# A change to a kernel

A Trainium2 kernel in Tile. Each change is traced through the code before it is run; then its result is given, and at the end why.

## The inputs

From the reference program:

~~~python
D_MODEL = 1024
BATCH = 1
SEQ = 512
DEPTH = 2
GRID_W = 64
CTX_LEN = 256
N_Q_HEADS = 8
N_KV_HEADS = 2
GQA_GROUP = N_Q_HEADS // N_KV_HEADS
HEAD_DIM = 128
ATTN_WIDTH = N_Q_HEADS * HEAD_DIM
KV_WIDTH = N_KV_HEADS * HEAD_DIM
ROPE_THETA = 10000.0
ROPE_FREQS = HEAD_DIM // 4
Q_BLOCK = 128
ATTN_SCALE = 1.0 / math.sqrt(HEAD_DIM)
GMLP_WIDTH = D_MODEL
GMLP_GROUPS = 4
GMLP_GROUP_DIM = GMLP_WIDTH // GMLP_GROUPS
CHUNK = 128
CONV_WIDTH = D_MODEL
CONV_KERNEL = 31
CONV_PAD = CONV_KERNEL // 2
N_BRANCHES = 3
D_FF = 4 * D_MODEL
EPS = 1e-6
Q_OFF = 0
K_OFF = Q_OFF + ATTN_WIDTH
V_OFF = K_OFF + KV_WIDTH
GU_OFF = V_OFF + KV_WIDTH
GV_OFF = GU_OFF + GMLP_WIDTH
CG_OFF = GV_OFF + GMLP_WIDTH
GATE_OFF = CG_OFF + 2 * CONV_WIDTH
IN_COLS = GATE_OFF + N_BRANCHES * D_MODEL
DEPTH_2 = 1
HEAD_DIM_2 = 64
GDN_HEADS = 6
GDN_CONV = 4
GDN_CHUNK = 64
GDN_WIDTH = GDN_HEADS * HEAD_DIM_2
NSA_HEADS = 6
NSA_KV_HEADS = 2
NSA_GROUP = NSA_HEADS // NSA_KV_HEADS
CMP_LEN = 32
WINDOW = 512
def setup_inputs(seed=0):
    out = dict(first_inputs(seed))
    for name, value in second_inputs(seed + 1).items():
        if name != "x":
            out[name + "_2"] = value
    return out
def setup_inputs(seed=0):
    import zlib
    import numpy as np
    out = dict(_drawn_inputs(seed))
    spreads = {}
    factors = {'ctx': 4.208,
     'q_norm_g': 8.0,
     'k_norm_g': 8.0,
     'conv_b': 7.147,
     'conv_norm_b': 8.0,
     'norm_mix_2': 5.479,
     'gdn_norm_2': 8.0,
     'nsa_q_norm_2': 8.0,
     'nsa_k_norm_2': 8.0,
     'cmp_pos_2': 6.276,
     'norm_ffn_2': 4.411}
    for name, (base, spread) in spreads.items():
        noise = np.random.default_rng([zlib.crc32(name.encode()), seed]).standard_normal(out[name].shape)
        drawn = base * np.exp(spread * noise) if base else spread * noise
        out[name] = __import__('jax').numpy.asarray(drawn.astype(out[name].dtype))
    for name, factor in factors.items():
        out[name] = (out[name] * factor).astype(out[name].dtype)
    return out
~~~

## The kernel

This version passes the check below. Parts that the changes do not touch are left out, as marked.

~~~python
import math
from contextlib import ExitStack
import numpy as np
import concourse.bass as bass
import concourse.tile as tile
from concourse import mybir
F32 = mybir.dt.float32
F32R = mybir.dt.float32r
AF = mybir.ActivationFunctionType
ALU = mybir.AluOpType
AX = mybir.AxisListType.X
PSUM = bass.MemoryType.PSUM
# ... lines 13 to 15 left out
KT = 8
S = 512
NCTX = 256
EPS = 1e-6
CW = 256
Q0, K0, V0, GU0, GV0, CG0, CG1, GA0, GG0, GC0 = (
    0, 1024, 1280, 1536, 2560, 3584, 4608, 5632, 6656, 7680)
PC_MIXPRE, PC_MIXPOST, PC_FFPRE, PC_FFPOST, PC_CB, PC_CNG, PC_CNB, PC_GN = range(0, 64, 8)
# ... lines 24 to 28 left out
K2_N = sum(math.prod(w) for _, w in K2)
class FM:
    def __init__(self, b, n, T, dt, name, new=None):
        self.b, self.n, self.T, self.dt, self.name = b, n, T, dt, name
        self.new = new or b.t
        self.per = S // T
        self.tiles = {}
    def k(self, i):
        t = i // self.per
        if t not in self.tiles:
            self.tiles[t] = self.new(f"{self.name}{t}", self.dt)
        o = (i % self.per) * self.T
        return self.tiles[t][:, o:o + self.T]
class Cols:
    def __init__(self, fm, c0, c1):
        self.fm, self.c0, self.c1, self.T = fm, c0, c1, c1 - c0
    def k(self, i):
        return self.fm.k(i)[:, self.c0:self.c1]
class Tiles:
    def __init__(self, tiles):
        self.tiles, self.T = tiles, S
# ... lines 50 to 55 stand in the diff
        self.T = T
        self.parts = [FM(b, n, 256, dt, f"{name}{i}", new) for i in range(T // 256)]
    def cut(self, c0, c1):
        return [(self.parts[a // 256], a, a + 256) for a in range(c0, c1, 256)]
class Stream:
    def __init__(self, name, T, ctx):
        self.name, self.T, self.nt, self.ctx = name, T, T // P, ctx
        self.halves = HALVES if T == S else ((0, T),)
def advance(g, n=1):
    for _ in range(n):
# ... lines 66 to 73 left out
class Builder:
    def __init__(self, es, tc, I):
        self.tc, self.nc, self.I = tc, tc.nc, I
# ... lines 77 to 80 left out
        self.wp = ent(tc.tile_pool(name="wp", bufs=2))
        self.sp = ent(tc.tile_pool(name="sp", bufs=4))
        self.tp = ent(tc.tile_pool(name="tp", bufs=NB["t"]))
        self.dp = ent(tc.tile_pool(name="dp", bufs=1, space=DRAM))
# ... lines 85 to 88 left out
    def nm(self, name):
        self.uid += 1
        return f"{name}_{self.uid}"
# ... lines 92 to 95 left out
    def n(self, name, T=S, dt=F32):
        return self.sp.tile([P, S], dt, tag="n", bufs=NB["n"], name=self.nm(name))[:, 0:T]
    def e(self, name, T=S, dt=F32):
        return self.sp.tile([P, S], dt, tag="e", bufs=NB["e"], name=self.nm(name))[:, 0:T]
    def psum(self, name="g"):
        return self.ps.tile([P, 512], F32, tag="g", bufs=4, name=self.nm(name))
# ... lines 102 to 104 left out
        return self.ps.tile([P, 1024], F32, tag="s2", bufs=2, name=self.nm(name))
    def small(self, n, name="sm"):
        return self.sp.tile([P, 24], F32, tag="sm", bufs=NB["sm"], name=self.nm(name))[:, 0:n]
    def tick(self, w=1.0):
        if self.in_bg:
            return
        self.bg_acc += self.bg_rate * w
        while self.bg and self.bg_acc >= 1.0:
            self.bg_acc -= 1.0
            self.run_bg()
    def run_bg(self):
        self.in_bg = True
        self.bg.pop(0)()
        self.in_bg = False
    def flush_bg(self):
# ... lines 120 to 135 stand in the diff
        return run
    def wload(self, ap, n=KT * P):
        nc = self.nc
        raw = self.wp.tile([P, KT * P], F32, tag="wr", bufs=NB["wr"], name=self.nm("wr"))[:, 0:n]
        nc.sync.dma_start(raw, ap)
        hi = self.wp.tile([P, KT * P], F32R, tag="wh", bufs=NB["wh"], name=self.nm("wh"))[:, 0:n]
        lo = self.wp.tile([P, KT * P], F32R, tag="wl", bufs=NB["wl"], name=self.nm("wl"))[:, 0:n]
        nc.scalar.copy(hi, raw)
        self.wcount += 1
        eng = nc.gpsimd if self.pool_share and self.wcount % self.pool_share == 0 else nc.vector
        eng.tensor_tensor(lo, raw, hi.bitcast(F32), ALU.subtract)
        return hi, lo
    def wload_t(self, ap):
        nc, r = self.nc, []
        raw = self.wp.tile([P, KT * P], F32, tag="wr", bufs=NB["wr"], name=self.nm("wr"))
        nc.sync.dma_start(raw, ap)
        for u in range(2):
            hi, lo = self.t("wth", F32R), self.t("wtl", F32R)
            self.split(raw[:, u * S:(u + 1) * S], hi, lo)
            r += [[w[:, k * P:(k + 1) * P] for w in (hi, lo)] for k in range(4)]
# ... lines 156 to 158 left out
        mm(ps, a[0], b[0], start=start, stop=False)
        mm(ps, a[0], b[1], start=False, stop=False)
        mm(ps, a[1], b[0], start=False, stop=stop)
    def gemm(self, ps, W, act, n=P, ks=range(KT), first=0, last=KT - 1):
        for k in ks:
            w = W[k] if len(W) == KT else [w[:, k * n:(k + 1) * n] for w in W]
            self.mm3(ps, w, [x.k(k) for x in act], k == first, k == last)
    def wload_tok(self, ap):
        r = []
        for u in range(2):
            W = self.wload(ap[u])
# ... lines 170 to 174 left out
    def split(self, src, hi, lo):
        self.nc.scalar.copy(hi, src)
        self.nc.vector.tensor_sub(lo, src, hi.bitcast(F32))
    def colsum(self, acc, T, ps=None):
        nc, nt = self.nc, T // P
        ps = self.psum2("cs") if ps is None else ps
# ... lines 181 to 183 left out
        nc.vector.tensor_reduce(ss, ps[:, :T].rearrange("p (a b) -> p a b", b=P), AX, ALU.add)
        return ss
    def rsqrt(self, ss, n, scale, post=None, rows=P):
        nc = self.nc
        v = self.small(n)[0:rows]
        nc.vector.tensor_scalar(v, ss, scale, EPS, op0=ALU.mult, op1=ALU.add)
        r = self.small(n)[0:rows]
        nc.gpsimd.tensor_tensor(r, v, self.mhalf[0:rows].to_broadcast([rows, n]), ALU.pow)
        if post is not None:
            r2 = self.small(n)[0:rows]
            nc.vector.tensor_scalar(r2, r, post, None, op0=ALU.mult)
            return r2
        return r
    def bcast(self, col, T, ps=None):
        ps = self.psum2("bc") if ps is None else ps
        for j in range(T // P):
            self.nc.tensor.transpose(ps[:, j * P:(j + 1) * P],
                                     col[:, j:j + 1].to_broadcast([P, P]), self.ident)
        return ps[:, :T]
    def add_sq(self, acc, src, k, tile, eng=None):
        nc = self.nc
        if k == 0:
            nc.scalar.activation(acc, src, AF.Square)
        else:
            sq = tile("sq", acc.shape[1])
            nc.scalar.activation(sq, src, AF.Square)
# ... lines 210 to 216 stand in the diff
            nc.vector.tensor_mul(u, x.k(k), bc)
            f = self.n("f", T)
            if B is None:
                nc.scalar.activation(hi.k(k), u, AF.Copy, scale=A[:, k:k + 1])
                nc.gpsimd.tensor_scalar(f, u, A[:, k:k + 1], 1.0, op0=ALU.mult, op1=ALU.mult)
# ... lines 222 to 228 stand in the diff
        x = FM(self, KT, T, F32, name)
        per = S // T
        for k in range(0, KT, per):
            x.k(k)
            self.nc.sync.dma_start(x.tiles[k // per], dram[:, k * T:(k + per) * T])
        return x
    def load_half(self, x, dram, i):
        T = dram.shape[1] // KT
        src = dram.rearrange("p (k t) -> p k t", t=T)
# ... lines 238 to 241 left out
    def store_half(self, x, dram, i):
        T = dram.shape[1] // KT
        dst = dram.rearrange("p (k t) -> p k t", t=T)
        for k, t in x.tiles.items():
            self.nc.sync.dma_start(dst[:, 2 * k:2 * k + 2, i * 256:i * 256 + 256],
                                   t.rearrange("p (k t) -> p k t", t=256))
    def store_x(self, x, dram):
        for i, t in x.tiles.items():
            self.nc.sync.dma_start(dram[:, i * S:(i + 1) * S], t)
    def setup(self):
        nc, I = self.nc, self.I
# ... lines 253 to 259 left out
    def setup_layers(self, pool):
        nc, I = self.nc, self.I
# ... lines 262 to 264 left out
        sc = pool.tile([P, 2 * KT], F32, name="scc")
        nc.scalar.activation(sc, self.cc, AF.Silu)
        self.st = pool.tile([P, KT, 32], F32, name="adast")
        nc.vector.memset(self.st, 0.0)
        nc.vector.tensor_copy(self.st[:, :, 0:2], sc.rearrange("p (k v) -> p k v", v=2))
# ... lines 270 to 276 left out
        nc, I, pool = self.nc, self.I, self.lp
# ... lines 278 to 282 left out
        nc, I, pool = self.nc, self.I, self.xp
# ... lines 284 to 290 left out
    def ada_jobs(self, l, c0, c1):
        nc = self.nc
        jobs = []
        v = {}
        def chunk(c, g):
            if g == 0:
                v[c] = self.psum("ada")[:, 0:CW]
            raw = self.wp.tile([P, KT * P], F32, tag="wr", bufs=NB["wr"], name=self.nm("wr"))
            nc.sync.dma_start(raw, self.I["ada_w"][l, c, g])
            for u in range(2):
                for h in range(2):
                    r = slice(64 * u + 32 * h, 64 * u + 32 * h + 32)
                    nc.tensor.matmul(v[c][r], self.st[:, 2 * g + u, :], raw[:, (2 * u + h) * CW:(2 * u + h + 1) * CW],
                                     start=(g == 0), stop=(g == 3))
        def row(c):
            r = self.lp.tile([P, CW], F32, tag="adarow", bufs=2, name=self.nm("adarow"))
            nc.vector.tensor_copy(r, v[c])
            v[c] = r
        def end(c):
            ps = self.psum("adat")[:, 0:CW]
            for b in range(2):
                nc.tensor.transpose(ps[:, b * P:(b + 1) * P], v[c][:, b * P:(b + 1) * P], self.ident)
            pv = ps.rearrange("p (b u h x) -> p h b u x", b=2, u=2, h=2)
            pc = self.pcol[l][:, PC_ADAB + 4 * c:PC_ADAB + 4 * c + 4]
            for x in range(2):
                dst = self.mod[l][:, c, x, :]
                for h in range(2):
                    nc.vector.tensor_reduce(dst[:, 2 * h:2 * h + 2], pv[:, h, :, :, x], AX, ALU.add)
                nc.vector.tensor_add(dst, dst, pc)
            del v[c]
        for c in range(c0, c1):
            for g in range(4):
                jobs.append(lambda c=c, g=g: chunk(c, g))
                if g == 1 and c > c0:
                    jobs.append(lambda c=c: end(c - 1))
            jobs.append(lambda c=c: row(c))
        return jobs + [lambda: None, lambda: end(c1 - 1)]
# ... lines 328 to 347 left out
        nc.scalar.activation(a, ps, AF.Copy, scale=g)
# ... lines 349 to 355 left out
    def kv(self, st, l, h, c0, c1):
        nc, T = self.nc, c1 - c0
        hv = [Cols(x, c0, c1) for x in h]
# ... lines 359 to 373 left out
        W = self.win_tok(l, V0)
# ... lines 375 to 382 left out
        for m, (a, sq) in enumerate(pend):
            bc = self.bcast(rs[m], T)
# ... lines 385 to 387 left out
    def attention(self, st, l, h, kvs, fill=()):
        nc, T, nqp = self.nc, st.T, st.nt // 2
        g = self.pcol[l][:, PC_QN:PC_QN + 1]
        O = FM(self, KT, T, F32, "o" + st.name)
        W = len(kvs) * 256
# ... lines 393 to 395 left out
        def project(hd, part):
# ... lines 397 to 410 left out
            self.split(a, *q)
            qs[hd] = [q, sq]
        def stats(hd):
            q, sq = qs[hd]
            ss = self.colsum(sq, T, self.psum("cs"))
            qs[hd] = [q, self.rsqrt(ss, st.nt, 1.0 / P, post=1.0 / math.sqrt(P))]
        def scores(hd, qp):
            q, rq = qs[hd]
            Ps = []
            for qt in (2 * qp, 2 * qp + 1):
                s = self.psum2("sc")
                for i, (K, V) in enumerate(kvs):
# ... lines 423 to 427 left out
                nc.vector.tensor_scalar(nb, mx, rq[:, qt:qt + 1], -1.0, op0=ALU.mult, op1=ALU.mult)
# ... lines 429 to 433 left out
                nc.gpsimd.tensor_scalar(p[:, :W], p[:, :W], rc, 1.0, op0=ALU.mult, op1=ALU.mult)
                Ps.append(p)
            work[hd, qp] = Ps
        def turn(hd, qp):
            Ps = work[hd, qp]
            PT = []
            for kp in range(nk // 2):
                tp = self.psum("pt")
# ... lines 442 to 446 left out
                self.split(tp, *pt)
                PT.append(pt)
            work[hd, qp] = PT
        def values(hd, qp):
            PT = work.pop((hd, qp))
            kv = hd // 4
            ov = self.psum("ov")[:, :256]
# ... lines 454 to 457 left out
            nc.scalar.copy(O.k(hd)[:, qp * 256:(qp + 1) * 256], ov)
# ... lines 459 to 461 left out
        first = -3 * nqp
        for t in range(first, n + lv):
# ... lines 464 to 481 left out
            if t in (-1, 0) and fill:
                fill.pop(0)()
        return O
    def split_fm(self, x, n, T, name):
        r = self.new_act(T, name, n)
        for k in range(n):
            self.split(x.k(k), r[0].k(k), r[1].k(k))
        return r
    def branch(self, st, l, h, act, wname, gate0, merged, ahead, out=None):
        nc, T = self.nc, st.T
        sg = FM(self, KT, T, F32, "sg")
        def gate(k):
            pg = self.psum("pg")[:, :T]
            self.gemm(pg, self.win(l, gate0 + k * P), h)
            nc.scalar.activation(sg.k(k), pg, AF.Sigmoid)
            self.tick()
# ... lines 498 to 516 stand in the diff
        ss = [self.small(4) for _ in range(st.nt)]
        for c in range(4):
            W = self.win_tok(l, GV0 + c * CW)
            for j in range(st.nt):
                ps = self.psum("gv")[:, :CW]
                self.gemm_tok(ps, W, h, j)
                o = (c % 2) * CW
                dst = gv[j][c // 2][:, o:o + CW]
                nc.scalar.activation(dst, ps, AF.Gelu_apprx_tanh)
                junk = self.e("junk", CW)
                nc.scalar.activation(junk, dst, AF.Square, accum_out=ss[j][:, c:c + 1])
                self.tick(0.5)
        for j in range(st.nt):
            s1 = self.small(1)
            nc.vector.tensor_reduce(s1, ss[j], AX, ALU.add)
            rs = self.rsqrt(s1, 1, 1.0 / D)
            for x in range(2):
                nc.gpsimd.tensor_scalar(gv[j][x], gv[j][x], rs, 1.0, op0=ALU.mult, op1=ALU.mult)
        act = self.new_act(T, "g")
        pend = None
        def finish(k, u):
            sv = self.psum("sv")[:, :T]
# ... lines 539 to 543 left out
            nc.vector.scalar_tensor_tensor(v.rearrange("p (a b) -> p a b", b=P),
                                           sv.rearrange("p (a b) -> p a b", b=P),
                                           self.pcol[l][:, PC_GN + k:PC_GN + k + 1], bs,
                                           op0=ALU.mult, op1=ALU.add)
            nc.gpsimd.tensor_tensor(u, u, v, ALU.mult)
            self.split(u, act[0].k(k), act[1].k(k))
            self.tick()
        for k in range(KT):
            ps = self.psum("gu")[:, :T]
            self.gemm(ps, self.win(l, GU0 + k * P), h)
# ... lines 554 to 560 left out
    def conv_jobs(self, st, l, h, Y):
        nc, T = self.nc, st.T
        pc = self.pcol[l]
        jobs = []
        for k in range(KT):
            gls = []
            def proj(k=k, gls=gls):
# ... lines 568 to 570 left out
                p2 = self.psum("c2")[:, :T]
                self.gemm(p2, self.win(l, CG1 + k * P), h)
                sg = self.e("csg", T)
                nc.scalar.activation(sg, p2, AF.Sigmoid)
                p1 = self.psum("c1")[:, :T]
                self.gemm(p1, self.win(l, CG0 + k * P), h)
                nc.vector.tensor_mul(gl[:, 15:15 + T], p1, sg)
                gls.append(gl)
            jobs.append(proj)
            for j in range(31):
                def tap(k=k, j=j, gls=gls):
                    w = pc[:, PC_CONV + j * KT + k:PC_CONV + j * KT + k + 1]
                    src = gls[0][:, j:j + T]
                    if j == 0:
                        nc.vector.tensor_scalar(Y.k(k), src, w, pc[:, PC_CB + k:PC_CB + k + 1],
                                                op0=ALU.mult, op1=ALU.add)
                    else:
                        nc.vector.scalar_tensor_tensor(Y.k(k), src, w, Y.k(k), op0=ALU.mult, op1=ALU.add)
                jobs.append(tap)
        order = [jobs[0], jobs[32]]
        for k in range(KT):
            order += jobs[32 * k + 1:32 * k + 32]
            if k + 2 < KT:
                order.append(jobs[32 * (k + 2)])
        return order
    def conv_act_jobs(self, st, l, Y, act):
        nc, T = self.nc, st.T
# ... lines 598 to 605 left out
        def center():
            mu = self.small(st.nt)
            nc.vector.tensor_scalar(mu, self.colsum(v["ss"], T), 1.0 / D, None, op0=ALU.mult)
            v["mu"] = mu
        def square():
            bc = self.bcast(v["mu"], T)
            acc = self.n("cacc2", T)
            for k in range(KT):
                nc.vector.tensor_sub(Y.k(k), Y.k(k), bc)
                self.add_sq(acc, Y.k(k), k, self.n)
# ... lines 616 to 618 left out
        def bcast():
            v["bc"] = self.bcast(v["rs"], T)
        def apply(k):
            nc.vector.tensor_mul(Y.k(k), Y.k(k), v["bc"])
            nc.scalar.activation(Y.k(k), Y.k(k), AF.Silu, scale=pc[:, PC_CNG + k:PC_CNG + k + 1],
                                 bias=pc[:, PC_CNB + k:PC_CNB + k + 1])
            self.split(Y.k(k), act[0].k(k), act[1].k(k))
        def first():
            bcast()
            for k in range(4):
                apply(k)
        nop = lambda: None
        return [mean, center, square, nop, nop, scale, first] + [lambda k=k: apply(k) for k in range(4, KT)]
    def acc(self, T, name="acc"):
        return self.sp.tile([P, 256], F32, tag="acc", bufs=4, name=self.nm(name))[:, 0:T]
    def norm_jobs(self, x, T, rs, A, B, hv):
        v = {}
        def step(k):
            if k == 0:
# ... lines 638 to 644 stand in the diff
            v["r"] = self.row_scale(acc(), T)
        def b():
            bc = self.bcast(v["r"], T)
            v["acc"] = self.acc(T, "xacc")
            for k in range(KT):
# ... lines 650 to 660 stand in the diff
        return [a, b, nop, nop, c, d]
    def spread(self, jobs, units):
        self.flush_bg()
        self.bg = list(jobs)
        self.bg_rate = len(self.bg) / units + 1e-6 if units else 1.0
    def mixer(self, st, l, h, kvs, early=(), jobs=lambda: ()):
        nc, T = self.nc, st.T
        with self.tc.tile_pool(name=f"mx{st.name}{l}", bufs=1) as self.xp:
            Y = FM(self, KT, T, F32, "y" + st.name)
            conv = self.conv_jobs(st, l, h, Y)
            fill, conv = conv[:2], conv[2:]
            O = self.attention(st, l, h, kvs, fill)
            n = len(conv) // (len(early) + 1)
            for i, j in enumerate(early):
                conv.insert((n + 1) * (i + 1) - 1, j)
            self.spread(conv, 45.0)
            merged = FM(self, KT, T, F32, "m" + st.name)
            act = self.new_act(T, "os")
            for k in range(KT):
                self.split(O.k(k), act[0].k(k), act[1].k(k))
            del O
            self.branch(st, l, h, lambda: act, "w_attn_o", GA0, merged, 4)
            self.setup_gmlp(l)
            act = self.gmlp(st, l, h)
            self.branch(st, l, h, lambda: act, "w_gmlp_o", GG0, merged, 2)
            self.flush_bg()
        act = self.new_act(T, "c")
        self.spread(self.conv_act_jobs(st, l, Y, act), None)
        self.run_bg()
        out = self.new_act(T, "m" + st.name)
# ... lines 691 to 773 stand in the diff
        dram = {n: self.dp.tile([P, KT * (S if n[0] == "x" else NCTX)], F32, name=n)
                for n in ("x1", "x2", "x3", "x4", "c1", "yc")}
        jobs = self.ada_jobs(0, 0, 4)
        for j in jobs[:-1]:
            j()
        ci = self.load_x(I["ctxT"], NCTX, "ci")
        rs = {}
        def stats(s, x, T):
            acc = self.n("acc", T)
            for k in range(KT):
                self.add_sq(acc, x.k(k), k, self.n, nc.vector)
# ... lines 785 to 788 left out
        jobs[-1]()
        self.setup_rope()
        h, kvs = {}, []
        for l in range(2):
            last = l == 1
            A = [self.fold(l, s, 1, PC_MIXPRE, True, "A") for s in range(2)]
            B = [self.shift(l, s, 0, "B") for s in range(2)]
            if not last:
                h[1] = self.new_act(NCTX, "hc")
                self.norm_apply(ci, NCTX, self.bcast(rs[1], NCTX), A[1], B[1], *h[1])
                del ci
                kvc = self.kv(sc, l, h[1], 0, NCTX)
                self.pool_share = 2
                xs = {}
# ... lines 803 to 809 stand in the diff
                self.spread(self.norm_jobs(xi, S, rs[0], A[0], B[0], h[0]), 7.0)
                y = FM(self, KT, NCTX, F32, "yc")
                self.run_bg()
                for k in range(KT):
                    ps = self.psum("woc")[:, :NCTX]
                    self.gemm(ps, self.wload(I["w_out"][l, k, 0]), mg)
                    nc.scalar.copy(y.k(k), ps)
                    self.tick()
                self.flush_bg()
                self.store_x(y, dram["yc"])
                del xi, y
                kvs = [self.kv(sx, l, h[0], *c) for c in HALVES] + [kvc]
            late = {}
            h2, sts = [], [sx]
            def context():
                late["G1"] = [self.fold(l, s, 2, PC_MIXPOST, False, "G1") for s in range(2)]
                late["A2"] = [self.fold(l, s, 4, PC_FFPRE, True, "A2") for s in range(2)]
                late["B2"] = [self.shift(l, s, 3, "B2") for s in range(2)]
                late["G2"] = [self.fold(l, s, 5, PC_FFPOST, False, "G2") for s in range(2)]
                if last:
                    return ()
                y, x = self.load_x(dram["yc"], NCTX, "yc"), self.load_x(I["ctxT"], NCTX, "xc")
                acc = self.acc(NCTX, "cacc")
                for k in range(KT):
                    self.add_sq(acc, y.k(k), k, self.n)
                h2.append(self.new_act(NCTX, "hc2"))
# ... lines 836 to 842 stand in the diff
            pre = []
            load = self.keeping(lambda k: self.wload(I["w_out"][l, k, 0]))
            for i, (c0, c1) in enumerate(HALVES):
                x, y = FM(self, KT, 256, F32, f"xm{i}"), FM(self, KT, 256, F32, f"yx{i}")
                self.load_half(x, src, i)
                acc = self.acc(256, "wacc")
                for n, (k, W) in enumerate(load(i)):
                    ps = self.psum("wo")[:, :256]
                    self.gemm(ps, W, [Cols(m, c0, c1) for m in mg])
                    nc.scalar.copy(y.k(k), ps)
                    self.add_sq(acc, y.k(k), n, self.e)
# ... lines 854 to 863 stand in the diff
                s, i = sts[si].ctx, c0 // 256
                x = FM(self, KT, 256, F32, f"xn{s}{i}")
                if s:
                    self.load_half(x, dram["c1"], 0)
                else:
                    self.load_half(x, dram[f"x{2 * l + 1}"], i)
                if s not in h:
                    h[s] = self.new_act(sts[si].T, "hb" if last else "hn")
# ... lines 872 to 882 stand in the diff
                    return
                for key, st, c in (("c", sc, (0, NCTX)), (0, sx, HALVES[0]), (1, sx, HALVES[1])):
                    if key == 1:
                        self.flush_bg()
                    kvs[key] = self.kv(st, 1, h[st.ctx], *c)
            with self.tc.tile_pool(name=f"ff{l}", bufs=1) as self.xp:
                self.ff(sts, h2, lambda n: I["w_ff1"][l, n, 0], lambda n, q: I["w_ff2"][l, n, q], pre, tail, after,
                        self.ada_jobs(1, 0, 12) if not last else ())
            del h2
            if not last:
                kvs = [kvs[0], kvs[1], kvs["c"]]
        return h[0], dram["x4"]
    def setup2(self):
        nc, I, pool = self.nc, self.I, self.bp
# ... lines 897 to 918 left out
        nc.vector.tensor_scalar(nel, nel, -1.0, None, op0=ALU.mult)
# ... lines 920 to 922 left out
    def conv2(self, ps, i):
# ... lines 924 to 926 left out
        nc.scalar.copy(raw, ps)
        nc.scalar.activation(y, ps, AF.Copy, scale=col(3))
        for d in range(1, 4):
            nc.vector.scalar_tensor_tensor(y[:, d:], raw[:, 0:S - d], col(3 - d), y[:, d:], op0=ALU.mult, op1=ALU.add)
# ... lines 931 to 936 left out
    def cmp_in(self, ps, i):
        self.X2[i] = self.t("x2").rearrange("p (h m) -> p h m", h=2)
        for hd in range(2):
            for par in range(2):
                dst = self.X2[i][par * 64:par * 64 + 64, hd, :]
                src = ps[hd * 64:hd * 64 + 64].rearrange("p (m e) -> p e m", e=2)[:, par, :]
                if hd == 0:
                    self.nc.scalar.copy(dst, src)
                else:
                    self.nc.vector.tensor_copy(dst, src)
    def nsa_q(self, ps, t):
        nc = self.nc
        sq = self.n("nsq")
        nc.scalar.activation(sq, ps, AF.Square)
        self.nsq[t] = sq
        z = [self.t("qz") for _ in range(2)]
# ... lines 953 to 957 left out
    def nsa_q_stats(self, t):
        nc = self.nc
        tp = self.psum2("nqt")
        sq = self.nsq.pop(t)
# ... lines 962 to 964 left out
        nc.vector.tensor_reduce(ss, tp.rearrange("p (a b) -> p a b", b=64), AX, ALU.add)
        nc.vector.tensor_copy(self.rqn[t][:, 0:8], self.rsqrt(ss, 8, 1.0 / 64, post=0.125))
        nc.vector.tensor_scalar(self.rqn[t][:, 8:16], self.rqn[t][:, 0:8], -1.0, None, op0=ALU.mult)
    def pool_in(self, ps, i):
        nc = self.nc
        u = cur = self.t("pu")
        nc.scalar.copy(u, ps)
# ... lines 972 to 1020 left out
    def small_cols_last(self):
# ... lines 1022 to 1028 left out
        for par in range(2):
            src = ps3[:, 24 * (par + 1):24 * (par + 2)].rearrange("p (j q x) -> p j q x", q=3, x=2)
            dst = self.glb.rearrange("p (j e) q -> p j e q", e=2)
            for x in range(2):
                nc.scalar.activation(dst[x * 64:x * 64 + 64, :, par, :], src[x * 64:x * 64 + 64, :, :, x], AF.Exp)
    def project_pre(self, h):
        I = self.I
# ... lines 1036 to 1040 left out
        for c0, c1 in HALVES:
# ... lines 1042 to 1052 left out
    def project_first(self, h):
        I = self.I
# ... lines 1055 to 1068 left out
        nc, I = self.nc, self.I
# ... lines 1070 to 1092 left out
    def kv_tok(self, h):
# ... lines 1094 to 1098 left out
        W = self.wload_tok(self.I["w_in2t"][0])
# ... lines 1100 to 1110 left out
        W = self.wload_tok(self.I["w_in2t"][1])
# ... lines 1112 to 1123 left out
    def compress(self, i):
# ... lines 1125 to 1139 left out
                raw = self.wp.tile([P, KT * P], F32, tag="wr", bufs=NB["wr"], name=self.nm("cw1"))
# ... lines 1141 to 1146 left out
        hid = self.n("hid")[0:62, 0:256]
# ... lines 1148 to 1354 left out
    def gdn_scan(self):
        nc, c = self.nc, self.c
        h64 = lambda a: a.rearrange("p (a b) -> p a b", b=64)
        bc = lambda a: a.unsqueeze(2).to_broadcast([a.shape[0], a.shape[1], 64])
# ... lines 1359 to 1365 left out
        oT, late = {}, {}
# ... lines 1367 to 1421 left out
    def out2(self, k, src):
        hi, lo = self.t("y2h", F32R), self.t("y2l", F32R)
        self.split(src, hi, lo)
        self.y2[0][k], self.y2[1][k] = hi, lo
    def nsa(self):
# ... lines 1427 to 1432 left out
        def scores(n, i):
# ... lines 1434 to 1440 left out
            if i == 0:
# ... lines 1442 to 1446 left out
                sc, sk, sw = s[:, 0:32], s[:, 32:160], s[:, 160:288]
            else:
# ... lines 1449 to 1452 left out
                sc, sk, sw = s[:, 0:32] if o else None, s[:, o:o + w], s2[:, 0:w]
# ... lines 1454 to 1487 left out
        def turn(n, gs):
# ... lines 1489 to 1491 left out
            for gi in gs:
# ... lines 1493 to 1502 left out
                dst = pt[n][gi // 2][:, (gi % 2) * 512:(gi % 2) * 512 + 512]
# ... lines 1504 to 1564 left out
    def second_block(self, h, xin, out):
        nc, I = self.nc, self.I
        sx = Stream("x", S, 0)
# ... lines 1568 to 1577 left out
        pre = []
        load = self.keeping(lambda k: self.wload(I["w_out2"][k, 0]))
        for i, (c0, c1) in enumerate(HALVES):
# ... lines 1581 to 1596 left out
            pre = [scale, apply]
# ... lines 1598 to 1600 left out
        def tail(si, c0, c1, y, acc):
            i = c0 // 256
            x = FM(self, KT, 256, F32, f"xo{i}")
            self.load_half(x, xd, i)
            for k in range(KT):
                nc.vector.tensor_add(x.k(k), x.k(k), y.k(k))
            self.store_half(x, out, i)
            return []
# ... lines 1609 to 1618 left out
            with tc.tile_pool(name="ps", bufs=4, space=PSUM) as b.ps:
# ... lines 1620 to 1640 left out
    T, N = x.shape
# ... lines 1642 to 1650 left out
def layout(i):
# ... lines 1652 to 1675 left out
    kc, vc, ks, vs, kw, vw = np.split(kv, 6, axis=1)
# ... lines 1677 to 1698 left out
    same = (a[:, None] // 64) == (a[None] // 64)
# ... lines 1700 to 1703 left out
    sc = (a % 64)[:, None] - np.arange(64)[None]
# ... lines 1705 to 1738 left out
~~~

## The check

Each version is built for the chip and then run in the instruction-level simulator with its race detector on. The run must end, and the outputs must be finite and agree with the reference within bounds. A version can fail by a data race, a semaphore race, a deadlock, NaN or inf, wrong values, a read of memory that it has not written, or a refusal by the build. The simulator fills memory that was never written with NaN and refuses most reads of bytes that still belong to an earlier tile. Tile gives a tile its slot at its first write; tiles of one tag take their slots in the order in which the code first writes them, while other ready work may be reordered; a deadlock over slots is found when the kernel is built.

## Change 1, to the kernel above

~~~diff
--- before.py
+++ after.py
@@ -50,6 +50,7 @@
     def k(self, i):
         return self.tiles[i]
 HALVES = ((0, 256), (256, 512))
+LATE, EXTRA = 1, 2
 NB = {"n": 5, "e": 2, "wr": 4, "wh": 4, "wl": 4, "gl": 3, "sm": 32, "t": 51}
 class Parts:
     def __init__(self, b, n, T, dt, name, new=None):
@@ -120,16 +121,16 @@
         while self.bg:
             self.run_bg()
         self.bg_acc = 0.0
-    def keeping(self, load, passes=2):
+    def keeping(self, load, passes=2, num=KT):
         kept = {}
         def run(number):
             n = NB["wh"] if number < passes - 1 else 0
-            ks = list(range(KT))[::-1] if number % 2 else list(range(KT))
+            ks = list(range(num))[::-1] if number % 2 else list(range(num))
             for i, k in enumerate(ks):
                 W = kept.pop(k, None)
                 if W is None:
                     W = load(k)
-                if i >= KT - n:
+                if i >= num - n:
                     kept[k] = W
                 yield k, W
                 del W
@@ -210,7 +211,7 @@
             (eng or nc.gpsimd).tensor_tensor(acc, acc, sq, ALU.add)
     def row_scale(self, acc, T):
         return self.rsqrt(self.colsum(acc, T), T // P, 1.0 / D)
-    def norm_apply(self, x, T, bc, A, B, hi, lo, ks=range(KT), spare=False):
+    def norm_apply(self, x, T, bc, A, B, hi, lo, ks=range(KT)):
         nc = self.nc
         for k in ks:
             u = self.n("u", T)
@@ -222,7 +223,7 @@
             else:
                 nc.scalar.activation(hi.k(k), u, AF.Identity, scale=A[:, k:k + 1], bias=B[:, k:k + 1])
                 nc.gpsimd.tensor_scalar(f, u, A[:, k:k + 1], B[:, k:k + 1], op0=ALU.mult, op1=ALU.add)
-            (nc.gpsimd if spare else nc.vector).tensor_tensor(lo.k(k), f, hi.k(k).bitcast(F32), ALU.subtract)
+            nc.vector.tensor_tensor(lo.k(k), f, hi.k(k).bitcast(F32), ALU.subtract)
     def new_act(self, T, name, n=KT):
         return [FM(self, n, T, F32R, name + "h"), FM(self, n, T, F32R, name + "l")]
     def load_x(self, dram, T, name):
@@ -498,19 +499,30 @@
         for k in range(ahead):
             gate(k)
         act = act()
+        def tile(k, c0, c1):
+            cut = lambda x: x.k(k)[:, c0:c1]
+            pb = self.psum("pb")[:, :c1 - c0]
+            self.gemm(pb, self.wload(self.I[wname][l, k, 0]), [Cols(x, c0, c1) for x in act])
+            if wname == "w_attn_o":
+                nc.vector.tensor_mul(cut(merged), pb, cut(sg))
+            else:
+                nc.vector.tensor_mul(cut(sg), pb, cut(sg))
+                nc.gpsimd.tensor_tensor(cut(merged), cut(merged), cut(sg), ALU.add)
+            if out:
+                self.split(cut(merged), cut(out[0]), cut(out[1]))
+            self.tick()
+        late = range(KT - LATE, KT) if out and not st.ctx else ()
         for k in range(KT):
-            pb = self.psum("pb")[:, :T]
-            self.gemm(pb, self.wload(self.I[wname][l, k, 0]), act)
-            if wname == "w_attn_o":
-                nc.vector.tensor_mul(merged.k(k), pb, sg.k(k))
+            if k in late:
+                tile(k, *HALVES[0])
             else:
-                nc.vector.tensor_mul(sg.k(k), pb, sg.k(k))
-                nc.gpsimd.tensor_tensor(merged.k(k), merged.k(k), sg.k(k), ALU.add)
-            if out:
-                self.split(merged.k(k), out[0].k(k), out[1].k(k))
-            self.tick()
+                tile(k, 0, T)
             if k + ahead < KT:
                 gate(k + ahead)
+        def rest():
+            for k in late:
+                tile(k, *HALVES[1])
+        return rest
     def gmlp(self, st, l, h):
         nc, T = self.nc, st.T
         gv = [[self.t("gv") for _ in range(2)] for _ in range(st.nt)]
@@ -638,7 +650,7 @@
                 v["bc"] = self.bcast(rs() if callable(rs) else rs, T)
             self.norm_apply(x, T, v["bc"], A, B, *hv, ks=(k,))
         return [lambda k=k: step(k) for k in range(KT)]
-    def chain_jobs(self, y, T, acc, G, x, A, B, hv, done=None, spare=False):
+    def chain_jobs(self, y, T, acc, G, x, A, B, hv, done=None):
         nc = self.nc
         v = {}
         def a():
@@ -650,11 +662,11 @@
                 u = self.n("ru", T)
                 nc.vector.tensor_mul(u, y.k(k), bc)
                 nc.vector.scalar_tensor_tensor(x.k(k), u, G[:, k:k + 1], x.k(k), op0=ALU.mult, op1=ALU.add)
-                self.add_sq(v["acc"], x.k(k), k, self.n)
+                self.add_sq(v["acc"], x.k(k), k, self.n, nc.vector if k == KT - 1 else None)
         def c():
             v["r"] = self.row_scale(v["acc"], T)
         def d():
-            self.norm_apply(x, T, self.bcast(v["r"], T), A, B, *hv, spare=spare)
+            self.norm_apply(x, T, self.bcast(v["r"], T), A, B, *hv)
             if done:
                 done()
         nop = lambda: None
@@ -691,83 +703,86 @@
         def rest():
             self.spread(jobs(), 7.0 if st.ctx else None)
             return act
-        self.branch(st, l, h, rest, "w_conv_o", GC0, merged, KT, out)
+        late = self.branch(st, l, h, rest, "w_conv_o", GC0, merged, KT, out)
         self.flush_bg()
-        return out
+        return out, late
     def ff(self, sts, hs, w1, w2, pre, tail, after, jobs=()):
         nc = self.nc
         self.nfy = sum(st.T for st in sts) // 64
         ys = [Parts(self, KT, st.T, F32, "fy" + st.name, self.fy) for st in sts]
+        hids, hid = {}, None
+        def hidden(q):
+            if q not in hids:
+                if q < 3:
+                    hids[q] = [self.new_act(st.T, "h" + st.name) for st in sts]
+                else:
+                    hids[q] = [[Parts(self, KT, st.T, F32R, f"h{p}" + st.name) for p in "hl"] for st in sts]
+            return hids[q]
+        def up(k, W, si, c0, c1):
+            T, q, k = c1 - c0, k // KT, k % KT
+            ps = self.psum("f1")[:, :T]
+            self.gemm(ps, W, [Cols(x, c0, c1) for x in hs[si]])
+            r = self.e("relu", T)
+            nc.scalar.activation(r, ps, AF.Relu)
+            cut = (lambda x: [(x, c0, c1)]) if q < 3 else (lambda x: x.cut(c0, c1))
+            parts = list(zip(*(cut(x) for x in hidden(q)[si])))
+            for (hi, a, b), _ in parts:
+                o = slice(a, b) if q < 3 else slice(0, 256)
+                nc.scalar.activation(hi.k(k)[:, o], r[:, a - c0:b - c0], AF.Square)
+            nc.gpsimd.tensor_tensor(r, r, r, ALU.mult)
+            for (hi, a, b), (lo, _, _) in parts:
+                o = slice(a, b) if q < 3 else slice(0, 256)
+                nc.vector.tensor_tensor(lo.k(k)[:, o], r[:, a - c0:b - c0], hi.k(k)[:, o].bitcast(F32), ALU.subtract)
+        def down(q, hid, k, W, si, c0, c1, acc=None, first=False):
+            T = c1 - c0
+            ps = self.psum("f2")[:, :T]
+            seg = (lambda x: Cols(x, c0, c1)) if q < 3 else (lambda x: x.parts[c0 // 256])
+            self.gemm(ps, W, [seg(x) for x in hid[si]])
+            for y, a, b in ys[si].cut(c0, c1):
+                p = ps[:, a - c0:b - c0]
+                if q == 0:
+                    nc.scalar.copy(y.k(k), p)
+                else:
+                    nc.vector.tensor_add(y.k(k), p, y.k(k))
+                if acc is not None:
+                    self.add_sq(acc, y.k(k), not first, self.e)
+        extra = 0 if len(sts) > 1 else EXTRA
+        self.spread(pre, None)
+        load = self.keeping(lambda k: self.wload(w1(k)), num=KT + extra)
+        for n, (c0, c1) in enumerate(HALVES):
+            for k, W in load(n):
+                for si in range(1, len(sts)):
+                    if not n:
+                        up(k, W, si, 0, sts[si].T)
+                up(k, W, 0, c0, c1)
+                self.tick()
+            if n == 0:
+                self.spread(jobs, 45.0)
         for q in range(4):
-            if q < 3:
-                hid = [self.new_act(st.T, "h" + st.name) for st in sts]
-                cut = lambda x, c0, c1: [(x, c0, c1)]
-                seg = lambda x, c0, c1: Cols(x, c0, c1)
-            else:
-                hid = [[Parts(self, KT, st.T, F32R, f"h{p}" + st.name) for p in "hl"] for st in sts]
-                cut = lambda x, c0, c1: x.cut(c0, c1)
-                seg = lambda x, c0, c1: x.parts[c0 // 256]
-            def up(k, W, si, c0, c1, eng=nc.vector):
-                T = c1 - c0
-                ps = self.psum("f1")[:, :T]
-                self.gemm(ps, W, [Cols(x, c0, c1) for x in hs[si]])
-                r = self.e("relu", T)
-                nc.scalar.activation(r, ps, AF.Relu)
-                for (hi, a, b), (lo, _, _) in zip(*(cut(x, c0, c1) for x in hid[si])):
-                    o = slice(a, b) if q < 3 else slice(0, 256)
-                    nc.scalar.activation(hi.k(k)[:, o], r[:, a - c0:b - c0], AF.Square)
-                nc.gpsimd.tensor_tensor(r, r, r, ALU.mult)
-                for (hi, a, b), (lo, _, _) in zip(*(cut(x, c0, c1) for x in hid[si])):
-                    o = slice(a, b) if q < 3 else slice(0, 256)
-                    eng.tensor_tensor(lo.k(k)[:, o], r[:, a - c0:b - c0], hi.k(k)[:, o].bitcast(F32), ALU.subtract)
-            def down(k, W, si, c0, c1, acc=None, first=False):
-                T = c1 - c0
-                ps = self.psum("f2")[:, :T]
-                self.gemm(ps, W, [seg(x, c0, c1) for x in hid[si]])
-                for y, a, b in ys[si].cut(c0, c1):
-                    p = ps[:, a - c0:b - c0]
-                    if q == 0:
-                        nc.scalar.copy(y.k(k), p)
-                    else:
-                        nc.vector.tensor_add(y.k(k), p, y.k(k))
-                    if acc is not None:
-                        self.add_sq(acc, y.k(k), not first, self.e)
-            if q == 0:
-                self.spread(pre, None)
-                load = self.keeping(lambda k: self.wload(w1(k)))
-                for n, (c0, c1) in enumerate(HALVES):
-                    for k, W in load(n):
-                        for si in range(1, len(sts)):
-                            if n:
-                                up(k, W, si, 0, sts[si].T)
-                        up(k, W, 0, c0, c1, nc.vector if n else nc.gpsimd)
-                        self.tick()
-                    if n == 0:
-                        self.spread(jobs, 45.0)
-            else:
-                for k in range(KT):
-                    W = self.wload(w1(q * KT + k))
-                    for si, st in enumerate(sts):
-                        up(k, W, si, 0, st.T)
-                    self.tick()
+            for k in range(KT + extra if q < 2 else q * KT, (q + 1) * KT):
+                W = self.wload(w1(k))
+                for si, st in enumerate(sts):
+                    up(k, W, si, 0, st.T)
+                self.tick()
+            hid = hids.pop(q)
             if q < 3:
                 for k in range(KT):
                     W = self.wload(w2(k, q))
                     for si, st in enumerate(sts):
-                        down(k, W, si, 0, st.T)
+                        down(q, hid, k, W, si, 0, st.T)
                     self.tick()
-            else:
-                self.flush_bg()
-                passes = [(si, 0, sts[si].T) for si in range(1, len(sts))] + [(0, *c) for c in HALVES]
-                load = self.keeping(lambda k: self.wload(w2(k, q)), len(passes))
-                for n, (si, a, b) in enumerate(passes):
-                    acc = self.acc(b - a, "facc")
-                    for i, (k, W) in enumerate(load(n)):
-                        down(k, W, si, a, b, acc, i == 0)
-                        self.tick()
-                    self.spread(tail(si, a, b, ys[si].parts[a // 256], lambda acc=acc: acc), None)
-                after()
-                self.flush_bg()
+                del hid
+        self.flush_bg()
+        passes = [(si, 0, sts[si].T) for si in range(1, len(sts))] + [(0, *c) for c in HALVES]
+        load = self.keeping(lambda k: self.wload(w2(k, 3)), len(passes))
+        for n, (si, a, b) in enumerate(passes):
+            acc = self.acc(b - a, "facc")
+            for i, (k, W) in enumerate(load(n)):
+                down(3, hid, k, W, si, a, b, acc, i == 0)
+                self.tick()
+            self.spread(tail(si, a, b, ys[si].parts[a // 256], lambda acc=acc: acc), None)
+        after()
+        self.flush_bg()
     def first_block(self):
         nc, I = self.nc, self.I
         sx, sc = Stream("x", S, 0), Stream("c", NCTX, 1)
@@ -803,7 +818,7 @@
                 def more():
                     xs["x"] = self.load_x(I["xT"], S, "xi")
                     return [lambda: stats(0, xs["x"], S)]
-                mg = self.mixer(sc, l, h[1], [kvc], jobs=more)
+                mg, _ = self.mixer(sc, l, h[1], [kvc], jobs=more)
                 xi = xs.pop("x")
                 self.pool_share = 0
                 h[0] = self.new_act(S, "hx")
@@ -836,7 +851,7 @@
                 sts.append(sc)
                 return self.chain_jobs(y, NCTX, lambda: acc, late["G1"][1], x, late["A2"][1], late["B2"][1],
                                        h2[0], lambda: self.store_x(x, dram["c1"]))
-            mg = self.mixer(sx, l, h[0], kvs, self.ada_jobs(0, 4, 12) if not last else (), context)
+            mg, last_part = self.mixer(sx, l, h[0], kvs, self.ada_jobs(0, 4, 12) if not last else (), context)
             G1, A2, B2, G2 = (late[n] for n in ("G1", "A2", "B2", "G2"))
             h2.insert(0, self.new_act(S, "hx2"))
             src, dst = (I["xT"] if l == 0 else dram["x2"]), dram[f"x{2 * l + 1}"]
@@ -854,10 +869,11 @@
                     self.tick()
                 pre = self.chain_jobs(y, 256, lambda acc=acc: acc, G1[0], x, A2[0], B2[0],
                                       [Cols(z, c0, c1) for z in h2[0]],
-                                      lambda x=x, i=i: self.store_half(x, dst, i), spare=(i == 0))
+                                      lambda x=x, i=i: self.store_half(x, dst, i))
                 if i == 0:
                     self.spread(pre, None)
-            del x, y, mg
+                    last_part()
+            del x, y, mg, last_part
             h, kvs, xn = {}, {}, {}
             def tail(si, c0, c1, y, acc):
                 T = c1 - c0
@@ -872,11 +888,10 @@
                 hv = [Cols(z, c0, c1) for z in h[s]]
                 if last:
                     return self.chain_jobs(y, T, acc, G2[s], x, self.nm2, None, hv,
-                                           lambda: self.store_half(x, dram["x4"], i), spare=(i == 0))
+                                           lambda: self.store_half(x, dram["x4"], i))
                 An, Bn = self.fold(1, s, 1, PC_MIXPRE, True, "A"), self.shift(1, s, 0, "B")
                 return self.chain_jobs(y, T, acc, G2[s], x, An, Bn, hv,
-                                       None if s else lambda: self.store_half(x, dram["x2"], i),
-                                       spare=(s == 1 or i == 0))
+                                       None if s else lambda: self.store_half(x, dram["x2"], i))
             def after():
                 if last:
                     self.project_pre(h[0])
~~~

### Trace

1. Hunks in order.
 - `LATE, EXTRA = 1, 2`: constants only.
 - `keeping`: gains `num=KT`; touches which weight pairs (tags "wh", "wl", 4 slots each) are kept.
 - `norm_apply`: loses `spare`; the `lo` subtract is always on `nc.vector`.
 - `branch`: the body becomes `tile(k, c0, c1)`; the last `LATE` tiles of a non-context branch with `out` are cut in halves, and `rest` is returned. Touches "g" PSUM, "wr"/"wh"/"wl", `sg`, `merged`, `out` (tag "t").
 - `chain_jobs`: loses `spare`; the last square add goes to `nc.vector`.
 - `mixer`: returns `(out, late)`.
 - `ff`: the first quarter may run `EXTRA` further tiles; context `up` moves to the first pass; `hids` holds hidden tiles by quarter.
 - `first_block`: unpacks the pair, calls `last_part()` between the two halves of the output projection, and drops `spare` in the remaining calls.

2. `keeping` with default `num`. `ks` is 0..7, and `n = NB["wh"] if number < passes - 1 else 0` gives 4 for number 0. The test `i >= num - n` is i >= 4, so k = 4, 5, 6, 7 are kept. Pass 1 walks 7, 6, 5, 4 by `kept.pop`, then loads 3, 2, 1, 0. With `num` 10 the kept ones are 6..9 and pass 1 starts at 9. The indices agree in both cases.

3. `spare` removal. The remaining printed calls are `step`, `d`, the context `norm_apply`, both `chain_jobs` in `tail`, the half loop and `context`; none still passes `spare`. VectorE reading two SBUF operands and writing SBUF is ordinary use of that engine. Closed.

4. `chain_jobs` passes `nc.vector if k == KT - 1 else None`. In `add_sq`, `(eng or nc.gpsimd).tensor_tensor(acc, acc, sq, ALU.add)` then adds on VectorE after GpSimd has written `acc` for k = 1..6. The accumulator is a Tile tile, so the read after write across engines gets its semaphore from Tile. Closed.

5. `branch`, layer 0 context stream: `late` is `()` because `st.ctx` is 1, so every k takes `tile(k, 0, T)` with T = 256. The column slices cover the whole block. For `w_attn_o` and `w_gmlp_o`, `out` is None, so `late` is empty and `tile(k, 0, 512)` matches the old body. `late` and `rest` have no name clash, since `mixer`'s own `rest` is in another scope.

6. `branch`, x stream, `w_conv_o`: `late` is `range(7, 8)`. k = 0..6 run full width. k = 7 runs `tile(7, 0, 256)`: the gemm fills a [128, 256] PSUM block, `sg`, `merged` and `out` get columns 0..255. The second half, columns 256..511 of `out[0].k(7)` and `out[1].k(7)`, is written only when `rest` runs `tile(7, 256, 512)`. Who reads these columns before then? Pass 0 of the output projection reads `Cols(m, c0, c1)` with c0, c1 = 0, 256. Pass 1 reads 256..511, after `last_part()` in the code. No unwritten read follows from this split.

7. "t" slots while the second half waits. `act` (16), `out` (16), the tile of `sg` and the tile of `merged` for k = 7 (2), and the context `hc2` (4 + 4) make 42. `x` and `y` of half 0 add 4 + 4, giving 50 of 51, if a slot is freed after its tile's last access. That fits by the printed counts, though lines about other users are left out. This place is tight and does not fail on printed evidence.

8. "wh" and "wl" slots at `last_part()`. The sequence in layer 0 is:
 - `load = self.keeping(lambda k: self.wload(I["w_out"][l, k, 0]))`, passes = 2.
 - i = 0: `for n, (k, W) in enumerate(load(i))` runs to exhaustion: k = 0..7 loaded. By step 2, the pairs for k = 4, 5, 6, 7 sit in `kept`.
 - `self.spread(pre, None)`, then `last_part()`.
 - i = 1: pass 1 multiplies by kept 7, 6, 5, 4 and then loads others.
 `last_part` calls `tile(7, 256, 512)`, whose gemm takes `self.wload(self.I[wname][l, k, 0])`. That allocates one more `hi` with `tag="wh", bufs=NB["wh"]` and one more `lo` with `tag="wl"`, both 4 slots. Are any of the four slots free at that point?

9. Count of the slots. Loads 0..3 of pass 0 release their slots after their gemms, and loads 4..7 take those four slots. Their last accesses are in pass 1, at `self.gemm(ps, W, [Cols(m, c0, c1) for m in mg])` with columns 256..511. So all four "wh" slots and all four "wl" slots belong to live tiles when the fifth pair makes its first write, `nc.scalar.copy(hi, raw)`.

10. Can a kept pair be freed before the fifth pair gets its slot? The pass 1 gemm for k = 7 runs `for k in ks` over all eight input tiles of `mg`, including `mg[0].k(7)` and `mg[1].k(7)` at columns 256..511. By step 6, those columns are written only by the `self.split(cut(merged), cut(out[0]), cut(out[1]))` of `tile(7, 256, 512)`. That split needs `merged`, which needs `pb`, which needs the fifth weight pair. The kept pair therefore waits for the fifth pair's result, and the fifth pair waits for a kept pair's slot.

11. Could reordering break the ring? Each edge is a data dependence or a slot dependence: kept W[7] release → pass 1 matmul → `out` second half → `last_part` matmul → fifth `hi` → slot of tag "wh". The other kept pairs 6, 5, 4 are read by gemms over the same `mg`, so they need the same columns. First writes within a tag follow code order, so the fifth pair cannot trade places. TensorE also completes matmuls in program order by the Trainium skill (TensorE: Matmul & The Clock Gate), and the `last_part` matmuls precede pass 1. Nothing printed frees a slot, so the ring holds on every schedule.

12. Does another place in the same code allocate "wh" between two keeping passes? In `ff` between pass 0 and pass 1 the background jobs are `ada_jobs`, which use "wr" alone, with `raw` fed directly to the matmul. The `chain_jobs` bodies take "n", "acc" and small tiles. So the older layout never asked for a fifth pair while four were kept, and only the `last_part()` call does.

13. `ff` remaining. Layer 0: `len(sts)` is 2, `extra` is 0; the context `up` moves to `if not n`, reading `hs[1]`, which the context jobs write before `self.flush_bg()` in `mixer`. Layer 1: `extra` is 2, `k` 8 and 9 go to `q` = 1 with k 0 and 1, and the loop `range(KT + extra if q < 2 else q * KT, ...)` gives 10..7 (empty) for q = 0, then 10..15 for q = 1, 16..23 for q = 2, 24..31 for q = 3. For layer 0 it gives 8..7 (empty) and 8..15. Every quarter is complete. `hids.pop(q)` returns the written tiles, and `hid` for q = 3 is kept past the loop. Closed.

14. Weighing. The slot cycle of steps 8 to 11 is met first, in layer 0, and is certain on every schedule. The "t" total of step 7 is only tight. No race, illegal operand or unwritten read was found. The forecast is a deadlock over the "wh"/"wl" slots, found when the kernel is built.

Verdict before the run: it deadlocks (chance of passing: 4 in 100).

### Result

The version deadlocked.

~~~text
DeadlockException: Deadlock detected!
Tile wh_2141_11296 (needed by I-11298, InstTensorCopy from kernel.py::144) is waiting for a slot of tag 'wh' of pool 'wp' (bufs=4); all of that tag's slots are held by wh_2118_11153, wh_2124_11189, wh_2129_11224, wh_2135_11260.
Tile wr_2232_11699 (needed by I-11700, InstDMACopy from kernel.py::141) is waiting for a slot of tag 'wr' of pool 'wp' (bufs=4); all of that tag's slots are held by wr_2140_11294, wr_2182_11521, wr_2221_11628, wr_2226_11663.
Tile ru_2167_11412 (needed by I-11413, InstTensorTensor from kernel.py::663) is waiting for a slot of tag 'n' of pool 'sp' (bufs=5); all of that tag's slots are held by sq_2158_11385, sq_2160_11391, sq_2162_11397, sq_2164_11403, sq_2166_11409.
If the tiles on a line above must be live at the same time, raise bufs= for their tag or give some of them another tag.
  line 1749, in kernel: with tile.TileContext(nc, schedule_with_timeline_sim=True) as tc:
~~~

## Trying a fix

Steps 8 to 11 found it: wh_2118, wh_2124, wh_2129 and wh_2135 are the kept pairs 4 to 7, and wh_2141 is `last_part()`'s pair, stopped at line 144. The "wr" line matches its raw wr_2140 and pass 1's loads; the "ru" line is likely downstream. The repair must leave that pair one slot.

~~~diff
--- before.py
+++ after.py
@@ -122,8 +122,8 @@
             self.run_bg()
         self.bg_acc = 0.0
-    def keeping(self, load, passes=2, num=KT):
+    def keeping(self, load, passes=2, num=KT, spare=0):
         kept = {}
         def run(number):
-            n = NB["wh"] if number < passes - 1 else 0
+            n = NB["wh"] - spare if number < passes - 1 else 0
             ks = list(range(num))[::-1] if number % 2 else list(range(num))
             for i, k in enumerate(ks):
@@ -857,5 +857,5 @@
             src, dst = (I["xT"] if l == 0 else dram["x2"]), dram[f"x{2 * l + 1}"]
             pre = []
-            load = self.keeping(lambda k: self.wload(I["w_out"][l, k, 0]))
+            load = self.keeping(lambda k: self.wload(I["w_out"][l, k, 0]), spare=1)
             for i, (c0, c1) in enumerate(HALVES):
                 x, y = FM(self, KT, 256, F32, f"xm{i}"), FM(self, KT, 256, F32, f"yx{i}")
~~~

Pass 0 now keeps only 5, 6 and 7. Pair 4 is free after its pass 0 gemm, so the pair of `last_part()` takes that slot and returns it before pass 1 loads 4. No pool grows, and other callers keep four pairs. The remaining risk is a second shortage behind the first: "t" stands near 50 of 51, and the "n" line may have a cause of its own. The message lists no "t" wait, which favours a pass. Chance of passing: 88 in 100.

The patched version passed the check.

The run confirms that a spare slot opens the ring, and that neither the "wr" nor the "n" line hid a second deadlock. It does not explain the "n" line or settle the "t" total; the patched version was not run on a chip. The patch cures the fault and keeps `last_part()`, `LATE` and `EXTRA`. It gives up one kept pair: in both layers the second pass loads k = 4 again. No printed line shows another place to mend.

## Why change 1 failed

The rule is Tile's: a tag's first writes keep code order, and a slot is freed only after its tile's last access. Tiles kept for a later pass must therefore leave a slot for any load of the same tag that is still to come and on whose result their own last use depends. Before the change, `out` was complete before the projection began, and its printed lines load no other weights between the passes, so keeping four pairs was safe.

On a chip. The build stops while the instructions are being ordered, so no program exists and nothing reaches a chip.

The trace in hindsight. Steps 8 to 11 decided the case and hold.

Step 12 rests partly on left-out lines: it concludes that "only the `last_part()` call does" after walking `ff` and the `chain_jobs` bodies, while much of the `second_block` loop, which also uses `keeping`, is cut. The patched version leaves that caller at four pairs and passes.

Step 7's 50 of 51 "t" slots adds up from the printed tiles, but other users are cut. The pass shows no deadlock over that tag, not the exact total.

The trace did not foresee the "wr" and "n" lines. The message does not say why the five squares stay held.

To carry over. When a weight load is moved between two passes of a loader that keeps tiles across them, count the kept tiles against the tag's slots, and check whether the pass that frees them needs that load's result.
